# A change to a kernel

A Trainium2 kernel in Tile for eight cores. Each change is traced through the code before it is run; then its result is given, and at the end why.

## The inputs

From the reference program:

~~~python
D_MODEL = 1024
BATCH = 1
SEQ = 512
DEPTH = 1
CHUNK = 64
QUERY_BLOCK = 128
HEAD_DIM = 64
SB_HEADS = 8
RW_HEADS = 8
BRANCH_WIDTH = 512
N_BRANCHES = 2
DECAY_LORA = 64
ICLR_LORA = 64
GATE_LORA = 160
D_FF = 2816
CONV_WIDTH = 3
NORM_EPS = 1e-6
GN_EPS = 64e-5
SB_COLS = 3 * BRANCH_WIDTH
RW_COLS = 3 * BRANCH_WIDTH + DECAY_LORA + ICLR_LORA + GATE_LORA
GATE_COLS = N_BRANCHES * D_MODEL
IN_COLS = SB_COLS + RW_COLS + GATE_COLS
kernel_name = "stickbreak_rwkv7_gated_hybrid"
_drawn_inputs = setup_float32
def setup_float32(seed: int = 0) -> dict:
    key = jax.random.key(0)
    ks = jax.random.split(key, 26)
    L = DEPTH
    def nrm(k, shape, scale):
        return scale * jax.random.normal(k, shape, jnp.float32)
    def gain(k, shape):
        return 1.0 + 0.02 * jax.random.normal(k, shape, jnp.float32)
    return {
        "x": jax.random.normal(ks[0], (BATCH, SEQ, D_MODEL), jnp.float32),
        "attn_norm_g": gain(ks[1], (L, D_MODEL)),
        "w_in": nrm(ks[2], (L, D_MODEL, IN_COLS), D_MODEL ** -0.5),
        "q_norm_g": gain(ks[3], (L, HEAD_DIM)),
        "k_norm_g": gain(ks[4], (L, HEAD_DIM)),
        "rwkv_shift_mu": jax.random.uniform(ks[5], (L, RW_COLS), jnp.float32),
        "decay_base": jax.random.uniform(ks[6], (L, BRANCH_WIDTH), jnp.float32, minval=-6.0, maxval=1.0),
        "decay_up": nrm(ks[7], (L, DECAY_LORA, BRANCH_WIDTH), 0.5 * DECAY_LORA ** -0.5),
        "iclr_base": jax.random.uniform(ks[8], (L, BRANCH_WIDTH), jnp.float32, minval=-1.0, maxval=1.0),
        "iclr_up": nrm(ks[9], (L, ICLR_LORA, BRANCH_WIDTH), 0.5 * ICLR_LORA ** -0.5),
        "out_gate_up": nrm(ks[10], (L, GATE_LORA, BRANCH_WIDTH), GATE_LORA ** -0.5),
        "key_k": 0.85 + 0.02 * jax.random.normal(ks[11], (L, BRANCH_WIDTH), jnp.float32),
        "key_a": gain(ks[12], (L, BRANCH_WIDTH)),
        "bonus_rk": nrm(ks[13], (L, RW_HEADS, HEAD_DIM), 0.1),
        "group_norm_w": gain(ks[14], (L, BRANCH_WIDTH)),
        "group_norm_b": nrm(ks[15], (L, BRANCH_WIDTH), 0.02),
        "branch_gate_b": nrm(ks[16], (L, N_BRANCHES, D_MODEL), 0.02),
        "w_branch": nrm(ks[17], (L, N_BRANCHES, BRANCH_WIDTH, D_MODEL), BRANCH_WIDTH ** -0.5),
        "w_out": nrm(ks[18], (L, D_MODEL, D_MODEL), D_MODEL ** -0.5),
        "ffn_norm_g": gain(ks[19], (L, D_MODEL)),
        "w_ffn_up": nrm(ks[20], (L, D_MODEL, 2 * D_FF), D_MODEL ** -0.5),
        "ffn_conv_w": nrm(ks[21], (L, CONV_WIDTH, 2 * D_FF), CONV_WIDTH ** -0.5),
        "ffn_conv_b": nrm(ks[22], (L, 2 * D_FF), 0.02),
        "w_ffn_down": nrm(ks[23], (L, D_FF, D_MODEL), D_FF ** -0.5),
    }
def setup_float32(seed=0):
    import zlib
    import numpy as np
    out = dict(_drawn_inputs(seed))
    spreads = {}
    factors = {'attn_norm_g': 3.549,
     'q_norm_g': 200.0,
     'k_norm_g': 200.0,
     'decay_up': 7.688,
     'key_k': 200.0,
     'key_a': 8.0,
     'group_norm_w': 185.15,
     'group_norm_b': 191.933,
     'branch_gate_b': 8.0,
     'ffn_norm_g': 21.847,
     'ffn_conv_b': 22.493}
    for name, (base, spread) in spreads.items():
        noise = np.random.default_rng([zlib.crc32(name.encode()), seed]).standard_normal(out[name].shape)
        drawn = base * np.exp(spread * noise) if base else spread * noise
        out[name] = __import__('jax').numpy.asarray(drawn.astype(out[name].dtype))
    for name, factor in factors.items():
        out[name] = (out[name] * factor).astype(out[name].dtype)
    return out
def setup_inputs():
    return {k: jnp.asarray(v).astype(jnp.bfloat16) for k, v in setup_float32(0).items()}
~~~

## The kernel

This version passes the check below. Parts that the changes do not touch are left out, as marked.

~~~python
from contextlib import ExitStack
import numpy as np
import ml_dtypes
import concourse.bass as bass
import concourse.tile as tile
from concourse import mybir
GROUPS = [list(range(8))]
AF = mybir.ActivationFunctionType
ALU = mybir.AluOpType
BF = mybir.dt.bfloat16
F32 = mybir.dt.float32
NORM_EPS = 1e-6
GN_EPS = 64e-5
DECAY_SCALE = float(np.exp(-0.5))
NEG = -1.0e30
WARM0 = 7
# ... lines 17 to 28 stand in the diff
    return {
        "x": (None, c, None),
        "decay_base": (None, c),
        "decay_up": (None, None, c),
        "iclr_base": (None, c),
        "iclr_up": (None, None, c),
        "out_gate_up": (None, None, c),
        "key_k": (None, c),
        "key_a": (None, c),
        "bonus_rk": (None, c, None),
        "group_norm_w": (None, c),
        "group_norm_b": (None, c),
        "branch_gate_b": (None, None, c),
        "w_ffn_down": (None, c, None),
    }
def _const_tables():
    i = np.arange(128)
    p, s = i[:, None], i[None, :]
    eye = (p == s).astype(np.float32)
    blk = lambda m: (p // m == s // m)
    t = {}
    t["ident"] = eye
    t["bd"] = blk(64).astype(np.float32)
    su = ((p < s) & blk(64)).astype(np.float32)
    iu = ((p <= s) & blk(64)).astype(np.float32)
    t["su64iu64"] = np.concatenate([su, iu], 1)
    t["ident2"] = 2 * eye
    t["nident2"] = -2 * eye
    t["ones"] = np.ones((128, 128))
    t["cent"] = eye - blk(64) / 64.0
    t["sl8su8"] = np.concatenate([(p > s) & blk(8), (p < s) & blk(8)], 1).astype(np.float32)
    for m in (16, 32):
        t["m%d" % m] = np.concatenate([(p >= s) & blk(m), (p <= s) & blk(m)], 1).astype(np.float32)
    t["maskneg"] = np.where(s > p, 0.0, NEG)
    t["ntri"] = -(p >= s).astype(np.float32)
    sel = np.zeros((128, 2, 64), np.float32)
    for h in range(2):
        sel[64 * h + np.arange(64), h, np.arange(64)] = 1
    t["sel"] = sel.reshape(128, 128)
    names = list(t)
    off, o = {}, 0
    for n in names:
        if n == "su64iu64":
            off["EARLY"] = o
# ... lines 73 to 79 stand in the diff
    nc = tc.nc
    V, A, G, T = nc.vector, nc.scalar, nc.gpsimd, nc.tensor
    mm = T.matmul
    pid = nc.sync.partition_id()
    ctab, coff, ptab = _const_tables()
    cdram = nc.inline_tensor(ctab, name="ctab")
    pdram = nc.inline_tensor(ptab, name="ptab")
    NCT = ctab.shape[1]
    NC1 = coff["EARLY"]
    with ExitStack() as es:
        P = es.enter_context(tc.sbuf_pool(name="sb", bufs=1))
        WK = es.enter_context(tc.sbuf_pool(name="wk", bufs=2))
        es2 = ExitStack()
        PR = es2.enter_context(tc.psum_pool(name="pr", bufs=4))
        PB = es2.enter_context(tc.psum_pool(name="pb", bufs=3))
        es.enter_context(tc.manual_schedule(engines={mybir.EngineType.Activation, mybir.EngineType.SP, mybir.EngineType.PE, mybir.EngineType.DVE, mybir.EngineType.Pool}))
        def ps(name):
            return PR.tile([128, 512], F32, name=name, tag="bank")
# ... lines 98 to 100 left out
            return PB.tile([128, 512], F32, name=name, tag="bank")
# ... lines 102 to 107 left out
        nc.sync.dma_start(out=xs[:], in_=ins["x"][0])
        rg8 = P.tile([8, 128], BF, name="rg8")
        nc.sync.dma_start(out=rg8[:], in_=ins["attn_norm_g"][0].rearrange("(k p) -> k p", p=128))
# ... lines 111 to 115 left out
            return ct[:, o:o + w] if o < NC1 else ct2[:, o - NC1:o - NC1 + w]
        ident = C("ident")
        wi = ins["w_in"][0].rearrange("(k p) c -> p k c", p=128)
        mu = ins["rwkv_shift_mu"]
        w_wa = P.tile([128, 8, 128], BF, name="w_wa")
        nc.sync.dma_start(out=w_wa[:], in_=wi[:, :, 3072:3200])
        rb = P.tile([4, 128], BF, name="rb")
        ra = P.tile([10, 64], BF, name="ra")
        w_rw = P.tile([128, 3, 8, 64], BF, name="w_rw")
        dup_w = P.tile([128, 64], BF, name="dup_w")
        nc.sync.dma_start(out=ra[0:3, :], in_=mu[0, 0:1536].rearrange("(i c) -> i c", i=3)[:, bass.ds(pid * 64, 64)])
        rows = ("decay_base", "iclr_base", "key_k", "key_a", "bonus_rk", "group_norm_w", "group_norm_b")
        one = P.tile([128, 512], BF, name="one")
        G.memset(one[:], 1.0)
# ... lines 130 to 139 stand in the diff
        G.memset(epsg[:], GN_EPS)
        rst = P.tile([128, 256], F32, name="rst")
        G.memset(rst[:], 1.0)
        G.memset(rst[:].rearrange("p (c t) -> p c t", t=64)[:, :, 0:1], 0.0)
        zero = P.tile([128, 128], BF, name="zero")
        G.memset(zero[:], 0.0)
        zero128 = zero[:]
        pwm = pl("pwm")
        for i in range(WARM0):
            mm(pwm[:], one[:, 0:128], one[:], start=True, stop=True)
        SET6, SET2, SET24, SET0 = "natural_log_exp_and_others", "sigmoid_and_others", "softplus", "exp_and_others"
        A.preload_act_table_set(SET6)
        junk = P.tile([64, 1024], BF, name="junk", tag="nla")
        ss = P.tile([64, 1], F32, name="ss")
        A.activation(junk[:], xs[:], AF.Square, accum_out=ss[:])
        rs1 = P.tile([64, 1], F32, name="rs1")
        A.activation(rs1[:], ss[:], AF.Ln, scale=1.0 / 1024, bias=epsn[0:64, :])
        A.activation(rs1[:], rs1[:], AF.Exp, scale=-0.5)
        A.preload_act_table_set(SET2)
        hn = P.tile([64, 1024], BF, name="hn", tag="nlb")
        V.tensor_scalar(hn[:], xs[:], rs1[:], None, ALU.mult)
        pg8 = pb("pg8")
        T.transpose(pg8[:].bitcast(BF)[:, 0:8], rg8[:], ident[0:8, 0:8])
        cG = P.tile([128, 8], F32, name="cG")
        V.tensor_copy(out=cG[:], in_=pg8[:].bitcast(BF)[:, 0:8])
        hl = P.tile([128, 8, 64], BF, name="hl")
        pt = ps("pt")
# ... lines 167 to 181 stand in the diff
        nc.sync.dma_start(out=w_rw[:, 1], in_=wi[:, :, bass.ds(pid * 64 + 2048, 64)])
        nc.sync.dma_start(out=dup_w[0:64, :], in_=ins["decay_up"][0])
# ... lines 184 to 191 stand in the diff
            T.transpose(pxb[:, k, :], xs[:, 128 * k:128 * k + 128], ident[0:64, 0:64])
        xT = P.tile([128, 8, 64], BF, name="xT")
        A.copy(xT[:], pxb)
        for i in range(WARM0B):
            mm(pwm[:], one[:, 0:128], one[:], start=True, stop=True)
        pc = ps("pc")
        T.transpose(pc[:].bitcast(BF)[:, 0:4], rb[:], ident[0:4, 0:4])
        cB = P.tile([128, 4], F32, name="cB")
        V.tensor_copy(out=cB[:], in_=pc[:].bitcast(BF)[:, 0:4])
        omB = P.tile([128, 3], F32, name="omB")
        V.tensor_scalar(omB[:], cB[:, 0:3], -1.0, 1.0, ALU.mult, ALU.add)
        qkg = P.tile([128, 1], F32, name="qkg")
        V.tensor_copy(out=qkg[:], in_=cB[:, 3:4])
        V.tensor_scalar(qkg[0:64, :], cB[0:64, 3:4], 0.125, None, ALU.mult)
# ... lines 206 to 218 left out
        nc.sync.dma_start(out=ogu[:, 0, :], in_=ins["out_gate_up"][0, 0:128, :])
        nc.sync.dma_start(out=ogu[64:96, 1, :], in_=ins["out_gate_up"][0, 128:160, :])
        rc = P.tile([34, 128], BF, name="rc")
        G.memset(rc[:], 0.0)
        nc.sync.dma_start(out=rc[8:10, :], in_=ins["branch_gate_b"][0])
        nc.sync.dma_start(out=rc[0:8, :], in_=ins["ffn_norm_g"][0].rearrange("(k p) -> k p", p=128))
        cw = ins["ffn_conv_w"][0].rearrange("t (h f) -> t h f", h=2)
        cbb = ins["ffn_conv_b"].rearrange("o (h f) -> o h f", h=2)
        for i in range(3):
            n = 128 if i < 2 else 96
            for t in range(3):
                nc.sync.dma_start(out=rc[10 + i * 6 + 2 * t:12 + i * 6 + 2 * t, 0:n], in_=cw[t, :, bass.ds(pid * 352 + 128 * i, n)])
            nc.sync.dma_start(out=rc[28 + 2 * i:30 + 2 * i, 0:n], in_=cbb[0, :, bass.ds(pid * 352 + 128 * i, n)])
        w_br = P.tile([128, 8, 1024], BF, name="w_br", tag="w_br")
        for n in range(2):
            nc.sync.dma_start(out=w_br[64 * n:64 * n + 64], in_=ins["w_branch"][0, n].rearrange("(h c) d -> c h d", c=64))
        w_o = P.tile([128, 8, 1024], BF, name="w_o", tag="w_o")
        nc.sync.dma_start(out=w_o[:], in_=ins["w_out"][0].rearrange("(k p) d -> p k d", p=128))
        w_up = P.tile([128, 2, 8, 352], BF, name="w_up")
        wu = ins["w_ffn_up"][0].rearrange("(k p) (h f) -> p k h f", p=128, h=2)
        for h in range(2):
            nc.sync.dma_start(out=w_up[:, h], in_=wu[:, :, h, bass.ds(pid * 352, 352)])
# ... lines 241 to 247 stand in the diff
                mm(dst, w[:, k, :], H[:, :, k, :], start=k == 0, stop=k == 7)
        def proj_packed(dst, w):
            for k in range(8):
                for h in range(2):
                    mm(dst[64 * h:64 * h + 64, 0:256], w[:, k, :], H[:, 4 * h:4 * h + 4, k, :], start=k == 0, stop=k == 7)
        j2 = lambda t: t[:].rearrange("p (j t) -> p j t", j=2)
        c4 = lambda t: t[:].rearrange("p j (c t) -> p (j c) t", t=64)
        def two(ap, n):
            return ap.unsqueeze(1).to_broadcast([128, 2, n])
        def v256(p):
            return p[:].rearrange("p (j c) -> p j c", j=2)
        def v128(p, o=0):
            return p[:, o:o + 256].rearrange("p (j c) -> p j c", j=2)
        cA = P.tile([128, 10], F32, name="cA")
# ... lines 262 to 264 left out
        pca = ps("pca")
        for h in range(2):
            mm(pca[64 * h:64 * h + 64, 0:10], ra[:], ident[0:10, 0:10], start=True, stop=True)
        V.tensor_copy(out=cA[:], in_=pca[:, 0:10])
        V.tensor_scalar(omA[:], cA[:, 0:3], -1.0, 1.0, ALU.mult, ALU.add)
        V.tensor_scalar(omKA[:], KA, -1.0, 1.0, ALU.mult, ALU.add)
# ... lines 271 to 274 left out
        def r_wa():
            pwa = [ps("pwa0"), ps("pwa1")]
# ... lines 277 to 279 left out
            for kh in range(2):
                for h in range(2):
                    for k in range(4 * kh, 4 * kh + 4):
                        mm(pwa[h][:, 0:256], w_wa[:, k, :], H[:, 4 * h:4 * h + 4, k, :], start=k == 0, stop=k == 7)
            for h in range(2):
                c = slice(256 * h, 256 * h + 256)
                A.activation(a[:, 256 * h + 1:256 * h + 257], pwa[h][:, 0:256], AF.Copy, scale=cB[:, 0:1])
                V.scalar_tensor_tensor(r.xwa[:, c], pwa[h][:, 0:256], omB[:, 0:1], a[:, c], ALU.mult, ALU.add)
            for h in range(2):
                c = slice(256 * h, 256 * h + 256)
                A.activation(r.xwa[0:64, c], r.xwa[0:64, c], AF.Tanh)
        def r_k():
            r.pk = ps("prk")
            proj_packed(r.pk, w_rw[:, 1])
        def shift_a(pp, i):
            a = WK.tile([128, 257], F32, name="shp", tag="shp")
            G.memset(a[0:64, 0:1], 0.0)
            A.activation(a[:, 1:257], pp[:, 0:256], AF.Copy, scale=cA[:, i:i + 1])
            A.activation(a[64:128, 0:1], pp[0:64, 255:256], AF.Copy, scale=cA[0:64, i:i + 1])
            return a
        def shift_v(pp, i, a, out):
            V.scalar_tensor_tensor(out, pp[:, 0:256], omA[:, i:i + 1], a[:, 0:256], ALU.mult, ALU.add)
        def r_ksh():
# ... lines 303 to 308 left out
        def r_u():
            pu = ps("pu")
            for h in range(2):
                mm(pu[64 * h:64 * h + 64, 0:256], dup_w[0:64, :], r.xwa[0:64, 256 * h:256 * h + 256], start=True, stop=True)
            pic = ps("pic")
# ... lines 314 to 320 left out
            V.tensor_tensor_scan(r.ls[:], rst[:], r.sg[:], 0.0, ALU.mult, ALU.add)
# ... lines 322 to 324 left out
            A.activation(r.ksq[:], r.xk[:], AF.Square, scale=KK)
            A.preload_act_table_set(SET6)
        def r_r():
            r.pr = ps("prr")
            proj_packed(r.pr, w_rw[:, 0])
        def r_n():
            pn = ps("pn")
# ... lines 332 to 334 left out
        def r_v():
            r.pv = pb("prv")
            proj_packed(r.pv, w_rw[:, 2])
        def r_E():
            A.activation(r.rn[:], r.rn[:], AF.Ln)
            A.activation(r.rn[:], r.rn[:], AF.Exp, scale=-0.5)
# ... lines 341 to 343 left out
            A.activation(E3[:], r.lm[:], AF.Exp, scale=-DECAY_SCALE)
            A.activation(E1[:], r.ls[:], AF.Exp, scale=DECAY_SCALE)
            A.activation(E2[:], r.ls[:], AF.Exp, scale=-DECAY_SCALE)
            r.a = shift_a(r.pr, 0)
# ... lines 348 to 360 left out
            G.tensor_scalar(fk[:], r.ic[:], KA, omKA[:], ALU.mult, ALU.add)
            r.k2 = P.tile([128, 256], F32, name="k2")
            G.tensor_tensor(r.k2[:], r.xk[:], fk[:], ALU.mult)
            shift_v(r.pr, 0, r.a, r.xr[:])
            r.E1, r.E2 = E1, E2
        def r_E2():
            V.tensor_tensor(r.AR[:, :, 128:256], j2(r.xr), j2(r.E2), ALU.mult)
            V.tensor_tensor(r.Kt[:], j2(r.k2), j2(r.E1), ALU.mult)
        def r_X():
# ... lines 370 to 372 left out
        def r_G():
            E4 = r.E2[:].rearrange("p (c t) -> p c t", t=64)[:, :, 63:64]
            e4b = E4.to_broadcast([128, 4, 64])
# ... lines 376 to 381 left out
            G.tensor_tensor(r.Dg[:], ident[0:64, 0:64].unsqueeze(1).to_broadcast([64, 8, 64]), e4s[:].unsqueeze(2).to_broadcast([64, 8, 64]), ALU.mult)
# ... lines 383 to 387 left out
        def r_A1():
            pa = [pl("pa0"), ps("pa1")]
            for j in range(2):
                for h in range(2):
                    hs = slice(64 * h, 64 * h + 64)
                    mm(pa[h][:, 128 * j:128 * j + 128], r.AR[hs, j, 0:128], r.Bt[hs, j, :], start=True, stop=True)
            for j in range(2):
                for h in range(2):
                    hs = slice(64 * h, 64 * h + 64)
                    mm(pa[h][:, 256 + 128 * j:384 + 128 * j], r.Bt[hs, j, :], r.AR[hs, j, 0:128], start=True, stop=True)
            msk = C("sl8su8").rearrange("p (u c) -> p u c", u=2).unsqueeze(2).to_broadcast([128, 2, 2, 128])
            for h in range(2):
# ... lines 400 to 402 left out
                G.tensor_tensor(it[:], n8[:, 1], two(ident, 128), ALU.add)
                r.INT[h], r.N8[h] = it, n8
            r.pb = pa
        def r_nb():
            for h in (1, 0):
# ... lines 408 to 410 left out
                G.tensor_tensor(gt[:], nt[:], two(ident, 128), ALU.subtract)
                r.GT[h] = gt
        def r_A2():
            p = [ps("pb%d" % h) for h in range(2)]
            for j in range(2):
                for h in range(2):
                    hs = slice(64 * h, 64 * h + 64)
# ... lines 418 to 422 left out
        def r_nk():
            p = [ps("pkm%d" % h) for h in range(2)]
            for j in range(2):
                for h in range(2):
                    hs = slice(64 * h, 64 * h + 64)
# ... lines 428 to 433 left out
        def r_s(h):
            p = ps("s%d" % h)
# ... lines 436 to 441 left out
            V.tensor_tensor(t[:].rearrange("p j (u c) -> p (j u) c", u=2), p[:].rearrange("p (a c) -> p a c", c=128), ident.unsqueeze(1).to_broadcast([128, 4, 128]), ALU.add)
            r.IS[h] = t
        def r_q(h):
            p = ps("q%d" % h)
# ... lines 446 to 452 left out
            V.tensor_tensor(iq[:], v[:, :, 128:256], two(C("ident2"), 128), ALU.add)
# ... lines 454 to 456 left out
        def r_x8(h):
            p = ps("x8%d" % h)
# ... lines 459 to 466 left out
        def r_tok():
            pat = ps("pat")
            patb = pat[:].bitcast(BF)[:, 0:256].rearrange("p (j c) -> p j c", j=2)
            for j in range(2):
                T.transpose(patb[:, j, :], r.AR[:, j, 0:128], ident)
            pp = ps("ptv")
# ... lines 473 to 480 left out
        def r_z(m, h):
            p = ps("z%d" % h)
# ... lines 483 to 488 left out
        def r_x(m, h):
            last = m == 32
            p = ps("xn%d" % h)
# ... lines 492 to 502 left out
            else:
                for u in (slice(0, 128), slice(128, 256)):
                    V.tensor_tensor(y[:, :, u], v[:, :, u], two(C("m%d" % m)[:, u], 128), ALU.mult)
            r.X[h] = y
        def r_av():
            pp = ps("pav")
# ... lines 509 to 514 left out
        def r_tk():
            pp = ps("ptm")
            tk = P.tile([128, 2, 2, 128], BF, name="tk")
            v = pp[:].bitcast(BF)[:, 0:512].rearrange("p (a j c) -> p a j c", a=2, j=2)
            for a, src in ((0, r.Bh), (1, r.Kh)):
                for j in range(2):
                    T.transpose(v[:, a, j, :], src[:, j, :], ident)
# ... lines 522 to 524 left out
        def r_qq(h):
            p = ps("qq%d" % h)
# ... lines 527 to 532 left out
        def r_ee(h):
            p = ps("ee%d" % h)
            v = v128(p)
            for j in range(2):
                mm(v[:, j, :], ident, r.Rt[h][:, j, :], start=True, stop=False)
# ... lines 538 to 541 left out
        def r_wp(h):
            p = ps("wp%d" % h)
            v = v128(p)
            for j in range(2):
                mm(v[:, j, :], ident, r.Q[h][:, j, :], start=True, stop=False)
# ... lines 547 to 552 left out
        def r_kv():
            r.pm = [ps("mg0"), ps("mg1")]
            for i in range(4):
                h, j = i // 2, i % 2
                for c in range(2):
                    cs = slice(64 * c, 64 * c + 64)
                    o = 256 + 64 * i
                    mm(r.pm[c][0:64, o:o + 64], r.Kk[cs, j, 64 * h:64 * h + 64], r.Vt[cs, j, 64 * h:64 * h + 64], start=i == 0, stop=True, skip_group_check=True)
        def r_mg():
            for i in range(4):
                h, j = i // 2, i % 2
                for c in range(2):
                    cs = slice(64 * c, 64 * c + 64)
                    p = r.pm[c]
                    mm(p[0:64, 64 * i:64 * i + 64], r.WP[h][cs, j, 0:64], r.Bk[cs, j, 64 * h:64 * h + 64], start=False, stop=True, skip_group_check=True)
            for i in range(4):
                h, j = i // 2, i % 2
                for c in range(2):
                    cs = slice(64 * c, 64 * c + 64)
                    p = r.pm[c]
                    o = 256 + 64 * i
                    mm(p[0:64, o:o + 64], r.Bk[cs, j, 64 * h:64 * h + 64], r.WP[h][cs, j, 64:128], start=False, stop=True, skip_group_check=True)
            for c in range(2):
# ... lines 576 to 578 left out
                V.tensor_tensor(mt[:], p[0:64, 0:256].rearrange("p (i c) -> p i c", c=64), r.Dg[:].rearrange("p (i c) t -> p i c t", c=2)[:, :, c, :], ALU.add)
                A.copy(gg[:], p[0:64, 256:512].rearrange("p (i c) -> p i c", c=64))
                r.MT[c], r.GG[c] = mt, gg
        def r_y1():
            r.py = pl("py")
            for h in range(2):
                hs = slice(64 * h, 64 * h + 64)
                for j in range(2):
                    mm(r.py[hs, 128 * j:128 * j + 128], r.Vt[:, j, hs], r.NK[h][:, j, 128:256], start=j == 0, stop=True, skip_group_check=True)
        def r_qt():
            pq = ps("pqt")
# ... lines 590 to 596 left out
            for h in range(2):
                hs = slice(64 * h, 64 * h + 64)
                for j in range(2):
                    mm(r.py[hs, 128 * j:128 * j + 128], r.WP[h][:, j, 64:128], r.NB[h][:, j, :], start=False, stop=True, skip_group_check=True)
        r.St = [None] * 8
        def r_ch(ch):
# ... lines 603 to 606 left out
            else:
                p = ps("chain")
                mm(p[0:64, 0:64], r.MT[c][:, i, :], r.St[ch][:], start=True, stop=True)
                V.tensor_tensor(t[:], p[0:64, 0:64], r.GG[c][:, i, :], ALU.add)
            r.St[ch + 1] = t
            nx = ch
            if nx > 0:
                h, j, c = nx // 4, (nx // 2) % 2, nx % 2
                hs = slice(64 * h, 64 * h + 64)
                mm(r.py[hs, 128 * j + 64 * c:128 * j + 64 * c + 64], r.St[nx][:], r.QT[:, 64 * nx:64 * nx + 64], start=False, stop=True, skip_group_check=True)
        def r_bo():
            brkm = P.tile([128, 128], BF, name="brkm")
            G.tensor_scalar(brkm[:], C("bd"), BRK, None, ALU.mult)
            pbo = ps("pbo")
            mm(pbo[:, 0:256], brkm[:], r.rk[:], start=True, stop=True)
            r.t1 = P.tile([128, 256], F32, name="t1", tag="lm")
            V.tensor_tensor(r.t1[:], pbo[:, 0:256], r.xv[:], ALU.mult)
            r.t2 = P.tile([128, 256], F32, name="t2", tag="rn")
            G.tensor_scalar(r.t2[:], r.t1[:], GB, None, ALU.add)
            G.tensor_tensor(r.t2[:], r.t2[:], s.gate[:], ALU.mult)
        def r_fin():
            mm(r.py[64:128, 192:256], r.St[7][:], r.QT[:, 448:512], start=False, stop=True, skip_group_check=True)
            r.pg1 = pb("ppg1")
            proj_half(r.pg1[:], w_pg[:, 1], 0)
            ysq = P.tile([128, 256], BF, name="ysq")
            A.activation(ysq[:], r.py[:, 0:256], AF.Square)
# ... lines 633 to 641 stand in the diff
            yn = P.tile([128, 256], F32, name="yn", tag="kk")
            V.tensor_tensor(rg[:], rg[:], s.gwg[:], ALU.mult)
            V.tensor_tensor(yn[:], r.py[:, 0:256], rg[:], ALU.mult)
            r.orw = P.tile([128, 512], BF, name="orw")
# ... lines 646 to 651 stand in the diff
            V.tensor_scalar(eg[:], p[:], s.cC[:, 9:10], -80.0, ALU.add, ALU.max)
            A.activation(eg[:], eg[:], AF.Exp, scale=-1.0)
            A.activation(eg[:], eg[:], AF.Ln, bias=1.0)
            A.activation(s.gsd[:, :, 1, :], eg[:].rearrange("p (r t) -> p r t", r=8), AF.Exp, scale=-1.0)
        def proj_half(dst, w, half):
            for k in range(4 * half, 4 * half + 4):
                mm(dst, w[:, k, :], H[:, :, k, :], start=k == 0, stop=k == 7)
        def s_qkP():
            s.pqk = pb("pqk")
            proj_full(s.pqk[:], w_sb)
        def s_qkA():
            s.qks = P.tile([128, 512], BF, name="qks", tag="qks")
            A.activation(s.qks[:], s.pqk[:], AF.Square)
            s.qk0 = P.tile([128, 512], F32, name="qk0")
            A.activation(s.qk0[:], s.pqk[:], AF.Copy, scale=qkg[:])
        def s_nrm():
            pms = pb("pms")
            mm(pms[:], C("bd"), s.qks[:], start=True, stop=True)
            s.qr = P.tile([128, 512], F32, name="qr", tag="qr")
            A.activation(s.qr[:], pms[:], AF.Ln, scale=1.0 / 64, bias=epsn[:])
            A.activation(s.qr[:], s.qr[:], AF.Exp, scale=-0.5)
        def s_qT():
            s.qT = P.tile([64, 512], BF, name="qT")
            G.tensor_tensor(s.qT[:], s.qk0[0:64, :], s.qr[0:64, :], ALU.mult)
        def s_kT():
            s.kT = P.tile([64, 512], BF, name="kT")
            G.tensor_tensor(s.kT[:], s.qk0[64:128, :], s.qr[64:128, :], ALU.mult)
        def shift_full(pp, rows, c, out):
            a = WK.tile([128, 513], F32, name="shf", tag="shf")
            b = WK.tile([128, 512], F32, name="shg", tag="shg", bufs=1)
            G.memset(a[rows, 0:1], 0.0)
            A.activation(a[rows, 1:513], pp[rows, :], AF.Copy, scale=cB[rows, c:c + 1])
            A.activation(b[rows, :], pp[rows, :], AF.Copy, scale=omB[rows, c:c + 1])
            G.tensor_tensor(out, a[rows, 0:512], b[rows, :], ALU.add)
        def s_vg(half):
# ... lines 687 to 689 left out
            if half == 1:
                s.vTs = P.tile([64, 512], BF, name="vTs", tag="vTs")
                A.copy(s.vTs[:], s.pg1[0:64, :])
                s.xg1 = P.tile([128, 512], F32, name="xg1", tag="xg1")
                shift_full(s.pg1, slice(64, 96), 2, s.xg1[64:96, :])
        def s_g(half):
# ... lines 696 to 698 left out
            if half == 1:
                s.xg0 = P.tile([128, 512], F32, name="xg0", tag="xg0")
                shift_full(s.pg0, slice(0, 128), 1, s.xg0[:])
        def s_vS():
            pvs = pb("pvs")
            pvv = pvs[:].bitcast(BF)[:, 0:256].rearrange("p (s c) -> p s c", s=4)
            for st in range(4):
                T.transpose(pvv[:, st, :], s.vTs[:, 128 * st:128 * st + 128], ident[0:64, 0:64])
            s.vS = P.tile([128, 4, 64], BF, name="vS")
            A.copy(s.vS[:], pvv)
        def s_zz():
            s.za, s.zb, s.zc = pb("za"), pb("zb"), pb("zc")
            s.zT = [s.za[:], s.zb[:, 0:384], s.zc[:, 0:256], s.zb[:, 384:512]]
            for b in range(4):
                mm(s.zT[b], s.kT[:, 128 * b:128 * b + 128], s.qT[:, 128 * b:512], start=b < 3, stop=True, skip_group_check=b == 3)
                mm(s.zT[b][:, 0:128], ident, C("maskneg"), start=False, stop=True, skip_group_check=True)
# ... lines 715 to 718 left out
        def s_sp():
# ... lines 720 to 727 left out
        def s_C(i):
            nl = s.nl
            if i == 0:
                s.u1 = P.tile([128, 256], F32, name="u1s")
                s.u0 = P.tile([128, 384], F32, name="u0s")
                G.tensor_tensor(s.u1[:, 128:256], nl[2][:, 128:256], nl[3], ALU.add)
                G.tensor_copy(out=s.u1[:, 0:128], in_=nl[2][:, 0:128])
                G.tensor_tensor(s.u0[:, 128:384], nl[1][:, 128:384], s.u1[:], ALU.add)
                G.tensor_copy(out=s.u0[:, 0:128], in_=nl[1][:, 0:128])
            b, w, src = [(3, 0, nl[3]), (2, 1, nl[3]), (2, 0, nl[2]), (1, 1, s.u1[:]), (1, 0, nl[1]), (0, 0, nl[0]), (0, 1, s.u0[:])][i]
            mm(s.zT[b][:, 128 * w:], s.nones[:] if w else s.tri[:], src, start=False, stop=True, skip_group_check=True)
        def s_e():
# ... lines 740 to 742 left out
            A.activation(wb[:], s.zb[:], AF.Exp)
            A.activation(wc[:], s.zc[:, 0:256], AF.Exp)
            A.activation(wa[:], s.za[:], AF.Exp)
            A.preload_act_table_set(SET6)
            s.wT = [wa[:], wb[:, 0:384], wc[:], wb[:, 384:512]]
        def s_av():
            po = pb("po")
            for b in range(4):
                mm(po[0:64, 128 * b:512], s.vS[:, b, :], s.wT[b], start=b == 0, stop=b == 3)
            s.osb = P.tile([64, 512], BF, name="osb", tag="vTs")
            V.tensor_copy(out=s.osb[:], in_=po[0:64, :])
        def s_cc():
            pcc = ps("pcc")
            T.transpose(pcc[:].bitcast(BF)[:, 0:34], rc[:], ident[0:34, 0:34])
            s.cC = P.tile([128, 34], F32, name="cC")
            V.tensor_copy(out=s.cC[:], in_=pcc[:].bitcast(BF)[:, 0:34])
            s.hb = P.tile([128, 2], F32, name="hb")
            V.tensor_scalar(s.hb[:], s.cC[:, 8:10], 0.5, None, ALU.mult)
            s.gsl = P.tile([128, 2, 512], BF, name="gsl")
            s.gsd = P.tile([128, 8, 2, 64], BF, name="gsd", tag="gsd")
        def gate_out(n, p):
            A.activation(s.gsl[:, n, :], p[:], AF.Tanh, scale=0.5, bias=s.hb[:, n:n + 1])
            G.tensor_scalar(s.gsd[:, :, n, :], s.gsl[:, n, :].rearrange("p (r t) -> p r t", r=8), 0.5, 0.5, ALU.mult, ALU.add)
        def s_pg0(half):
            if half == 0:
                s.ppg0 = pb("ppg0")
            proj_half(s.ppg0[:], w_pg[:, 0], half)
            if half == 1:
                s.ug = P.tile([128, 512], F32, name="ug", tag="ug")
                A.copy(s.ug[:], s.ppg0[:])
        def s_t0():
            A.preload_act_table_set(SET0)
            t0 = P.tile([128, 512], BF, name="t0")
            A.activation(t0[:], s.xg0[:], AF.Tanh, scale=0.5)
            t1g = P.tile([128, 512], BF, name="t1g")
            A.activation(t1g[64:96, :], s.xg1[64:96, :], AF.Tanh, scale=0.5)
            gate_out(0, s.ug)
            s.sg0 = P.tile([128, 512], BF, name="sg0")
            s.sg1 = P.tile([128, 512], BF, name="sg1")
            G.tensor_scalar(s.sg0[:], t0[:], 0.5, 0.5, ALU.mult, ALU.add)
            G.tensor_scalar(s.sg1[64:96, :], t1g[64:96, :], 0.5, 0.5, ALU.mult, ALU.add)
        def s_gate():
            pgt = pb("pgt")
            for h in range(2):
                o = pgt[64 * h:64 * h + 64, 0:256]
                mm(o, ogu[:, 0, :], s.sg0[:, 256 * h:256 * h + 256], start=True, stop=False)
                mm(o, ogu[64:96, 1, :], s.sg1[64:96, 256 * h:256 * h + 256], start=False, stop=True)
            s.gate = P.tile([128, 256], F32, name="gate", tag="E3")
            V.tensor_copy(out=s.gate[:], in_=pgt[:, 0:256])
            s.gwg = P.tile([128, 256], F32, name="gwg", tag="ls")
            G.tensor_scalar(s.gwg[:], s.gate[:], GW, None, ALU.mult)
# ... lines 794 to 825 stand in the diff
        for g in range(2):
            gs = slice(4 * g, 4 * g + 4)
            V.tensor_tensor(pr[:, gs].rearrange("p c n t -> p c (n t)"), ups[g], GA[:, gs].rearrange("p c n t -> p c (n t)"), ALU.mult)
            V.tensor_tensor(mx[:, gs], pr[:, gs, 0, :], pr[:, gs, 1, :], ALU.add)
            for i in range(2):
                for oc in range(4 * i, 4 * i + 4):
                    for k in range(4 * g, 4 * g + 4):
                        mm(p2[i][:, 64 * (oc % 4):64 * (oc % 4) + 64], w_o[:, k, 128 * oc:128 * oc + 128], mx[:, k, :], start=oc % 4 == 0 and k == 0, stop=True, skip_group_check=True)
        for i in range(2):
            gs = slice(4 * i, 4 * i + 4)
            V.tensor_tensor(x2[:, gs], p2[i][:, 0:256].rearrange("p (c t) -> p c t", c=4), xT[:, gs], ALU.add)
            A.activation(xsq[:, gs], x2[:, gs], AF.Square)
        pm = ps("pm")
        for k in range(8):
            mm(pm[:, 0:64], C("ones"), xsq[:, k, :], start=k == 0, stop=k == 7)
        r2 = P.tile([128, 64], F32, name="r2")
        A.activation(r2[:], pm[:, 0:64], AF.Ln, scale=1.0 / 1024, bias=epsn[:])
        A.activation(r2[:], r2[:], AF.Exp, scale=-0.5)
        A.preload_act_table_set("silu_and_others")
        x2g = P.tile([128, 8, 64], F32, name="x2g", tag="xg0")
# ... lines 846 to 860 stand in the diff
        es2.close()
        PF = es.enter_context(tc.psum_pool(name="pf", bufs=6))
        PD = es.enter_context(tc.psum_pool(name="pd", bufs=2))
# ... lines 864 to 871 stand in the diff
            for k in ks:
                mm(pf[i][hf][0:n, c:c + 256], w_up[:, hf, k, 128 * i:128 * i + n], H2[:, 4 * hh:4 * hh + 4, k, :], start=k == 0, stop=k == 7)
        cc = es.enter_context(tc.collective(replica_groups=GROUPS, shared_outs=[ex[:]], sems=8))
        for i, hf in ((0, 0), (0, 1), (1, 0)):
            up(0, i, hf, range(4))
        for hh in range(2):
            c = 256 * hh
            for i in range(3):
                n = 128 if i < 2 else 96
                uu = [None] * 2
                for hf in range(2):
                    p = pf[i][hf]
                    up(hh, i, hf, range(4 if hh == 0 and 2 * i + hf < 3 else 0, 8))
                    c0 = 10 + 6 * i + hf
                    u = WK.tile([128, 256], F32, name="u%d" % hf, tag="u%d" % hf)
                    A.activation(u[0:n, :], p[0:n, c:c + 256], AF.Identity, scale=cC[0:n, c0 + 4:c0 + 5], bias=cC[0:n, 28 + 2 * i + hf:29 + 2 * i + hf])
                    for d in (1, 2):
                        lo = d if hh == 0 else 0
                        V.scalar_tensor_tensor(u[0:n, lo:256], p[0:n, c + lo - d:c + 256 - d], cC[0:n, c0 + 4 - 2 * d:c0 + 5 - 2 * d], u[0:n, lo:256], ALU.mult, ALU.add)
                    uu[hf] = u
                sl = WK.tile([128, 256], F32, name="sl", tag="sl")
                A.activation(sl[0:n, :], uu[0][0:n, :], AF.Silu)
                G.tensor_tensor(act[0:n, i, c:c + 256], sl[0:n, :], uu[1][0:n, :], ALU.mult)
        pds = [PD.tile([128, 512], F32, name="pd", tag="d") for _ in range(2)] + [PF.tile([128, 512], F32, name="pd", tag="f") for _ in range(6)]
        pds += [PD.tile([128, 512], F32, name="pd", tag="d") for _ in range(2)] + [PF.tile([128, 512], F32, name="pd", tag="f") for _ in range(2)]
        def down(q):
            for c in range(2):
                p = pds[2 * q + c]
                cs = slice(512 * c, 512 * c + 512)
                ts = slice(128 * q, 128 * q + 128)
                mm(p[:], place[:, ts], x2t[:, cs], start=True, stop=False)
                for i in range(3):
# ... lines 904 to 920 stand in the diff
        finish(0)
        down(3)
        finish(1)
        finish(2)
        finish(3)
~~~

## The check

Each version is built for the chip and then run in the instruction-level simulator with its race detector on. The run must end, and the outputs must be finite and agree with the reference within bounds. A version can fail by a data race, a semaphore race, a deadlock, NaN or inf, wrong values, a read of memory that it has not written, or a refusal by the build. The simulator fills memory that was never written with NaN and refuses most reads of bytes that still belong to an earlier tile. Tile gives a tile its slot at its first write; tiles of one tag take their slots in the order in which the code first writes them, while other ready work may be reordered; a deadlock over slots is found when the kernel is built.

## Change 1, to the kernel above

~~~diff
--- before.py
+++ after.py
@@ -17,12 +17,12 @@
 WARM0B = 14
 WARM1 = 4
 WARM2 = 2
-WARM3 = 7
+WARM3 = 1
 ORDER = """
 r_wa r_k r_ksh r_u r_r r_n r_v s_qkP r_E s_qkA r_A1 s_pg0:0
 r_s:0 r_s:1 s_pg0:1 s_nrm r_nb r_q:0 r_q:1 r_X s_vg:0 s_qT s_kT r_x8:0 r_x8:1 s_vg:1 r_E2 r_tok r_z:16:0 r_z:16:1 s_g:0 r_A2 r_x:16:0 r_x:16:1 s_g:1 r_nk r_z:32:0 r_z:32:1 s_vS s_zz r_G
 r_av r_x:32:0 r_x:32:1 s_sp s_cc r_tk r_qq:0 r_qq:1 s_t0 r_kv r_ee:0 r_ee:1 s_C:0 r_wp:0 r_wp:1 s_C:1 r_mg r_y1 r_qt
-r_ch:0 r_ch:1 s_C:2 r_ch:2 s_C:3 r_ch:3 s_C:4 r_ch:4 s_C:5 r_ch:5 s_C:6 s_e s_gate r_ch:6 r_bo s_av x_O r_fin x_R r_eg x_G
+r_ch:0 r_ch:1 s_C:2 r_ch:2 s_C:3 r_ch:3 s_C:4 r_ch:4 s_C:5 r_ch:5 s_C:6 s_e s_gate r_ch:6 r_bo s_av x_O r_fin r_up x_R r_eg x_G
 """
 def input_shard_spec():
     c = ("core_a", "core_b", "hbm")
@@ -73,7 +73,7 @@
         off[n] = (o, t[n].shape[1])
         o += t[n].shape[1]
     full = np.concatenate([t[n] for n in names], 1).astype(ml_dtypes.bfloat16)
-    place = np.zeros((64, 960), np.float32)
+    place = np.zeros((128, 960), np.float32)
     place[np.arange(64), 448 + np.arange(64)] = 1
     return full, off, place.astype(ml_dtypes.bfloat16)
 def kernel(tc, ins, outs):
@@ -130,10 +130,13 @@
         G.memset(rb[:], 0.0)
         epsn = P.tile([128, 1], F32, name="epsn")
         G.memset(epsn[:], NORM_EPS)
-        G.dma_start(out=rb[0:2, :], in_=mu[0, 1536:1792].rearrange("(k p) -> k p", p=128))
+        H = P.tile([128, 8, 8, 64], BF, name="H", tag="H")
+        es1 = ExitStack()
+        cc1 = es1.enter_context(tc.collective(replica_groups=GROUPS, shared_outs=[H[:]], sems=2))
+        nc.sync.dma_start(out=rb[0:2, :], in_=mu[0, 1536:1792].rearrange("(k p) -> k p", p=128))
         for i in range(7):
-            G.dma_start(out=ra[3 + i:4 + i, :], in_=ins[rows[i]][0, 0:1, :] if i == 4 else ins[rows[i]][0:1, :])
-        G.dma_start(out=rb[2:3, 64:96], in_=mu[0:1, 1792:1824])
+            nc.sync.dma_start(out=ra[3 + i:4 + i, :], in_=ins[rows[i]][0, 0:1, :] if i == 4 else ins[rows[i]][0:1, :])
+        nc.sync.dma_start(out=rb[2:3, 64:96], in_=mu[0:1, 1792:1824])
         nc.sync.dma_start(out=rb[3:4, 0:64], in_=ins["q_norm_g"][0:1, :])
         nc.sync.dma_start(out=rb[3:4, 64:128], in_=ins["k_norm_g"][0:1, :])
         epsg = P.tile([128, 1], F32, name="epsg")
@@ -167,15 +170,14 @@
         ptb = pt[:].bitcast(BF)[:, 0:512].rearrange("p (k t) -> p k t", k=8)
         for k in range(8):
             T.transpose(ptb[:, k, :], hn[:, 128 * k:128 * k + 128], ident[0:64, 0:64])
-        H = P.tile([128, 8, 8, 64], BF, name="H", tag="H")
-        def gather(dst, src, make):
-            with tc.collective(replica_groups=GROUPS, shared_outs=[dst[:]], sems=2) as cc:
-                for i in range(2):
-                    ks = slice(4 * i, 4 * i + 4)
-                    make(ks)
-                    inc = cc.remote_dma_broadcast_einops(dst[:, :, ks, :].rearrange("p r k t -> p r (k t)"), src[:, ks, :].rearrange("p k t -> p (k t)"), remote_sem=cc.sems[i], repeat="R p f -> S p R f")
-                    cc.wait_inc(cc.sems[i], inc, acquire=[dst[:, :, ks, :]])
-        gather(H, hl, lambda ks: V.tensor_tensor(hl[:, ks], ptb[:, ks], cG[:, ks].unsqueeze(2).to_broadcast([128, 4, 64]), ALU.mult))
+        def gather(cc, dst, src, make):
+            for i in range(2):
+                ks = slice(4 * i, 4 * i + 4)
+                make(ks)
+                inc = cc.remote_dma_broadcast_einops(dst[:, :, ks, :].rearrange("p r k t -> p r (k t)"), src[:, ks, :].rearrange("p k t -> p (k t)"), remote_sem=cc.sems[i], repeat="R p f -> S p R f")
+                cc.wait_inc(cc.sems[i], inc, acquire=[dst[:, :, ks, :]])
+        gather(cc1, H, hl, lambda ks: V.tensor_tensor(hl[:, ks], ptb[:, ks], cG[:, ks].unsqueeze(2).to_broadcast([128, 4, 64]), ALU.mult))
+        es1.close()
         def hold(tile_ap, src_ap):
             G.tensor_copy(out=tile_ap, in_=src_ap)
         hold(w_rw[0:1, 1, 0, 0:1], hl[0:1, 7, 0:1])
@@ -184,8 +186,7 @@
         nc.sync.dma_start(out=dup_w[64:128, :], in_=ins["iclr_up"][0])
         for i in (0, 2):
             nc.sync.dma_start(out=w_rw[:, i], in_=wi[:, :, bass.ds(pid * 64 + (1536 + 512 * i), 64)])
-        OB = P.tile([128, 8, 128], BF, name="OB")
-        V.memset(OB[:], 0.0)
+        OB = P.tile([128, 8, 64], BF, name="OB")
         px = ps("px")
         pxb = px[:].bitcast(BF)[:, 0:512].rearrange("p (k t) -> p k t", k=8)
         for k in range(8):
@@ -241,7 +242,7 @@
         w_dn = P.tile([128, 3, 1024], BF, name="w_dn")
         nc.sync.dma_start(out=w_dn[:, 0:2, :], in_=ins["w_ffn_down"][0, 0:256, :].rearrange("(k p) d -> p k d", p=128))
         nc.sync.dma_start(out=w_dn[0:96, 2, :], in_=ins["w_ffn_down"][0, 256:352, :])
-        place = P.tile([64, 512], BF, name="place")
+        place = P.tile([128, 512], BF, name="place")
         nc.sync.dma_start(out=place[:], in_=pdram[:, bass.ds(448 - pid * 64, 512)])
         def proj_full(dst, w):
             for k in range(8):
@@ -633,9 +634,6 @@
             pv = ps("pv")
             mm(pv[:, 0:256], C("bd"), ysq[:], start=True, stop=True)
             proj_half(r.pg1[:], w_pg[:, 1], 1)
-            pw2 = ps("pw2")
-            for i in range(WARM3):
-                mm(pw2[:], one[:, 0:128], one[:], start=True, stop=True)
             rg = P.tile([128, 256], F32, name="rg", tag="sg")
             A.activation(rg[:], pv[:, 0:256], AF.Ln, scale=1.0 / 64, bias=epsg[:])
             A.activation(rg[:], rg[:], AF.Exp, scale=-0.5)
@@ -646,6 +644,19 @@
             for h in range(2):
                 hs = slice(64 * h, 64 * h + 64)
                 V.tensor_tensor(r.orw[64:128, 256 * h:256 * h + 256], yn[hs, :], r.t2[hs, :], ALU.add)
+        def up_branch(n):
+            ns = slice(64 * n, 64 * n + 64)
+            for g in range(2):
+                for c in range(4):
+                    oc = 4 * g + c
+                    for k in range(8):
+                        mm(r.ups[g][:, c, ns], w_br[ns, k, 128 * oc:128 * oc + 128], OB[ns, k, :], start=n == 0 and c == 0 and k == 0, stop=True, skip_group_check=True)
+        def r_up():
+            r.ups = [ps("up0")[:].rearrange("p (c f) -> p c f", c=4), ps("up1")[:].rearrange("p (c f) -> p c f", c=4)]
+            pw2 = ps("pw2")
+            for i in range(WARM3):
+                mm(pw2[:], one[:, 0:128], one[:], start=True, stop=True)
+            up_branch(0)
         def r_eg():
             p = r.pg1
             eg = P.tile([128, 512], F32, name="eg", tag="ug")
@@ -794,32 +805,25 @@
         GA = P.tile([128, 8, 2, 64], BF, name="GA")
         def x_O():
             r.cc = es3.enter_context(tc.collective(replica_groups=GROUPS, shared_outs=[OB[:], GA[:]], sems=3))
-            send(0, OB[0:64, :, 0:64], s.osb[:].rearrange("p (r t) -> p r t", r=8), "R p S t -> S p R t")
+            send(0, OB[0:64], s.osb[:].rearrange("p (r t) -> p r t", r=8), "R p S t -> S p R t")
         def send(i, dst, src, pat):
             inc = r.cc.remote_dma_broadcast_einops(dst, src, remote_sem=r.cc.sems[i], rearrange=pat)
             r.cc.wait_inc(r.cc.sems[i], inc, acquire=[dst])
         es3 = ExitStack()
         def x_R():
-            send(1, OB[64:128, :, 64:128], r.orw[64:128, :].rearrange("p (r t) -> p r t", r=8), "R p S t -> S p R t")
+            send(1, OB[64:128], r.orw[64:128, :].rearrange("p (r t) -> p r t", r=8), "R p S t -> S p R t")
         def x_G():
             send(2, GA[:].rearrange("p r n t -> p r (n t)"), s.gsd[:].rearrange("p r n t -> p r (n t)"), "R p S f -> S p R f")
             es3.close()
-        steps = {f.__name__: f for f in (r_wa, r_k, r_ksh, r_u, r_r, r_n, r_v, r_E, r_E2, r_X, r_G, r_A1, r_nb, r_A2, r_nk, r_s, r_q, r_x8, r_tok, r_z, r_x, r_av, r_tk, r_qq, r_ee, r_wp, r_kv, r_mg, r_y1, r_qt, r_ch, r_bo, r_fin, r_eg, s_qkP, s_qkA, s_nrm, s_qT, s_kT, s_vg, s_g, s_vS, s_zz, s_sp, s_C, s_e, s_av, s_cc, s_pg0, s_t0, s_gate, x_O, x_R, x_G)}
+        steps = {f.__name__: f for f in (r_wa, r_k, r_ksh, r_u, r_r, r_n, r_v, r_E, r_E2, r_X, r_G, r_A1, r_nb, r_A2, r_nk, r_s, r_q, r_x8, r_tok, r_z, r_x, r_av, r_tk, r_qq, r_ee, r_wp, r_kv, r_mg, r_y1, r_qt, r_ch, r_bo, r_fin, r_up, r_eg, s_qkP, s_qkA, s_nrm, s_qT, s_kT, s_vg, s_g, s_vS, s_zz, s_sp, s_C, s_e, s_av, s_cc, s_pg0, s_t0, s_gate, x_O, x_R, x_G)}
         for step in ORDER.split():
             name, *args = step.split(":")
             steps[name](*[int(a) for a in args])
         cC = s.cC
         pr = P.tile([128, 8, 2, 64], BF, name="pr", tag="gsd")
         mx = P.tile([128, 8, 64], BF, name="mx", tag="xk")
-        ups = []
-        for g in range(2):
-            p = ps("up")
-            v = p[:].rearrange("p (c f) -> p c f", c=4)
-            for c in range(4):
-                oc = 4 * g + c
-                for k in range(8):
-                    mm(v[:, c, :], w_br[:, k, 128 * oc:128 * oc + 128], OB[:, k, :], start=k == 0, stop=k == 7)
-            ups.append(v)
+        up_branch(1)
+        ups = r.ups
         p2 = [ps("p2"), ps("p2")]
         x2 = P.tile([128, 8, 64], F32, name="x2", tag="qr")
         xsq = P.tile([128, 8, 64], BF, name="xsq", tag="n80")
@@ -846,15 +850,17 @@
         V.tensor_tensor(x2g[:], x2[:], cC[:, 0:8].unsqueeze(2).to_broadcast([128, 8, 64]), ALU.mult)
         h2 = P.tile([128, 8, 64], BF, name="h2", tag="n81")
         H2 = P.tile([128, 8, 8, 64], BF, name="H2", tag="H")
-        gather(H2, h2, lambda ks: V.tensor_tensor(h2[:, ks], x2g[:, ks], r2[:].unsqueeze(1).to_broadcast([128, 4, 64]), ALU.mult))
+        with tc.collective(replica_groups=GROUPS, shared_outs=[H2[:]], sems=2) as cc2:
+            gather(cc2, H2, h2, lambda ks: V.tensor_tensor(h2[:, ks], x2g[:, ks], r2[:].unsqueeze(1).to_broadcast([128, 4, 64]), ALU.mult))
         x2b = P.tile([128, 8, 64], BF, name="x2b", tag="is0")
         A.copy(x2b[:], x2[:])
         pxt = ps("pxt")
         pxv = pxt[:].bitcast(BF)
         for k in range(8):
             T.transpose(pxv[0:64, 128 * k:128 * k + 128], x2b[:, k, :], ident)
-        x2t = P.tile([64, 1024], BF, name="x2t", tag="xg1")
-        V.tensor_copy(out=x2t[:], in_=pxv[0:64, :])
+        x2t = P.tile([128, 1024], BF, name="x2t", tag="xg1")
+        G.memset(x2t[64:128, :], 0.0)
+        V.tensor_copy(out=x2t[0:64, :], in_=pxv[0:64, :])
         pwm = ps("pwm2")
         for i in range(WARM1):
             mm(pwm[:], x2b[:, 0:2, :].rearrange("p k t -> p (k t)"), one[:], start=True, stop=True)
@@ -864,8 +870,8 @@
         act = P.tile([128, 3, 512], BF, name="act")
         pf = [[PF.tile([128, 512], F32, name="pf", tag="f") for hf in range(2)] for i in range(3)]
         part = P.tile([128, 4, 1024], BF, name="part", tag="w_br")
-        ex = P.tile([64, 8, 8, 256], BF, name="ex", tag="w_o")
-        sh = [P.tile([64, 256], BF, name="sh%d" % q) for q in range(4)]
+        ex = P.tile([128, 8, 8, 128], BF, name="ex", tag="w_o")
+        sh = [P.tile([128, 128], BF, name="sh%d" % q) for q in range(4)]
         def up(hh, i, hf, ks):
             n = 128 if i < 2 else 96
             c = 256 * hh
@@ -904,17 +910,17 @@
                     n = 128 if i < 2 else 96
                     mm(p[:], act[0:n, i, ts], w_dn[0:n, i, cs], start=False, stop=i == 2)
                 copy2(1 if q == 0 else c, part[:, q, cs], p[:])
-            inc = cc.remote_dma_broadcast_einops(ex[:, q], part[:, q], remote_sem=cc.sems[q], rearrange="R (S p) (f n) -> S (p f) R n", sizes={"S": 8, "f": 4})
+            inc = cc.remote_dma_broadcast_einops(ex[:, q], part[:, q], remote_sem=cc.sems[q], rearrange="R (S p) (f n) -> S (p f) R n", sizes={"S": 8, "f": 8})
             cc.wait_inc(cc.sems[q], inc, acquire=[ex[:, q]])
         def finish(q):
             p = pds[8 + q]
             for r in range(8):
-                mm(p[0:64, 0:256], ident[0:64, 0:64], ex[:, q, r, :], start=r == 0, stop=r == 7)
-            V.tensor_copy(out=sh[q][:], in_=p[0:64, 0:256])
+                mm(p[:, 0:128], ident, ex[:, q, r, :], start=r == 0, stop=r == 7)
+            V.tensor_copy(out=sh[q][:], in_=p[:, 0:128])
             fin = ex[:, 4 + q]
             inc = cc.remote_dma_broadcast_einops(fin, sh[q][:], remote_sem=cc.sems[4 + q], repeat="R p f -> S p R f")
             cc.wait_inc(cc.sems[4 + q], inc, acquire=[fin])
-            nc.sync.dma_start(out=outs[0][0, 128 * q:128 * q + 128, :].rearrange("(r t) (f n) -> (t f) r n", r=8, f=4), in_=fin)
+            nc.sync.dma_start(out=outs[0][0, 128 * q:128 * q + 128, :].rearrange("(r t) (f n) -> (t f) r n", r=8, f=8), in_=fin)
         down(0)
         down(1)
         down(2)
~~~

### Trace

1. Hunks, in order.
- WARM3 goes from 7 to 1; `r_up` enters ORDER between `r_fin` and `x_R`.
- The `place` table grows to 128 rows.
- `H` and its collective (`cc1`, 2 sems) open earlier; the `rb`/`ra` loads move from Pool to `nc.sync`.
- `gather` takes a collective; `es1.close()` follows the first gather.
- `OB` becomes [128, 8, 64], with no memset.
- The `place` tile becomes [128, 512].
- `pw2` leaves `r_fin`; `up_branch` and `r_up` are added, with `up0`, `up1`, `pw2` in tag "bank".
- `x_O`/`x_R` destinations become `OB[0:64]` and `OB[64:128]`; `up_branch(1)` replaces the old `ups` loop.
- `cc2` wraps the H2 gather; `x2t` becomes [128, 1024].
- `ex` becomes [128, 8, 8, 128], `sh` [128, 128], f=8; `finish` uses 128 partitions.

2. Moved loads. `G.memset(rb[:], 0.0)` precedes `nc.sync.dma_start(out=rb[0:2, :] ...)`. Pool and SP are different queues, but both accesses go through tile `rb`, so Tile places the wait. These are plain bf16 copies. The Trainium skill's DMA page gives plain copies to SP or ACT and keeps cast and accumulate for Pool, so the new issuer is legal. `ra[3+i]` gets 64 columns for i = 0, 3 and 6 alike, rows 3, 6 and 9.

3. Early `cc1`. Could a peer write `H` while its bytes hold something else? `H` is the first tile written under tag "H"; `H2` comes much later, so nothing earlier occupies the slot. The two sends still follow `make(ks)`, for ks 0:4 on sems[0] and 4:8 on sems[1]. Each has `cc.wait_inc(cc.sems[i], inc, acquire=[dst[:, :, ks, :]])`, and `es1.close()` comes before the first projection reads `H`. Between open and close stand loads, memsets, transposes and the norm, none touching `H`. The collective `r.cc` is likewise held open across several steps. No semaphore is shared between two live counts here.

4. `OB` without memset: is any byte read unwritten? The old block-diagonal form needed zeros in [0:64, :, 64:128] and [64:128, :, 0:64]. The new shape has no such columns. `send(0, OB[0:64], ...)` writes 64 partitions × 8 × 64 from `osb` [64, 8, 64], and `send(1, OB[64:128], ...)` fills the other half the same way. `up_branch(0)` reads only `OB[0:64, k, :]` for k 0..7, and `up_branch(1)` only the upper half. Every byte read has a writer.

5. Is `OB[0:64]` read before it arrives? `x_O` stands before `r_fin` in ORDER and ends in `r.cc.wait_inc(r.cc.sems[0], inc, acquire=[OB[0:64]])`; `r_up` comes later. The collective is still open, yet reading an acquired part of an open collective is also what `finish` does with `ex[:, q]`. Peers writing the upper half touch partitions 64–127 only. For the upper half, `x_R` acquires `OB[64:128]` before `up_branch(1)`, after `x_G` closes the stack.

6. Can the new PE wait form a cycle across cores? PE stops in `r_up` until all eight cores have sent `osb`. That send needs `s_av`, placed ahead of `x_O`, and nothing from `r_up`. After `r_up`, `x_R` needs `orw`, whose last PE inputs are in `r_fin` (`pv`, the final `py` product) and `r_bo`, all earlier in PE order. No cycle.

7. Accumulation bits. `start=n == 0 and c == 0 and k == 0` fires once per bank. M is 128, so it clears the 2 KiB bank over all four quadrants. First trip: g=0, c=0, k=0 writes columns 0:64; k=1..7 add. At c=1, k=0 columns 128:192 have clear bits and are overwritten, then added to. Last of n=0: g=1, c=3, columns 384:448. For n=1, c=0, k=0 writes columns 64:128, still clear, so it overwrites; c=3 ends at 448:512. As the Trainium skill's PSUM page states, a matmul without the first flag overwrites where the bit is clear. All 512 columns are filled, with branch 0 at f 0:64 and branch 1 at 64:128, matching `GA`'s n order.

8. Row tiles. n=0 uses rows 0–63 and n=1 rows 64–127 into the same banks, and different row tiles of one tiling mode may not write one bank × quadrant at once. The order is up0/n0 (32 matmuls), up1/n0 (32), up0/n1 (32), up1/n1 (32). At the switch, the neighbours are up1 (n=0) and up0 (n=1), different banks; 32 matmuls separate the two uses of each bank. The Trainium skill's TensorE page says MATMULs start and end in program order, so the up0/n0 group ends no later than the up1/n0 matmuls that follow it. Overlap of the last up1/n0 with the first up0/n1 lands in separate banks.

9. Slots of "bank", 4. First writes from `r_fin` on: `pv`, `pw2`, `up0`, `up1`, then `p2`, `p2`, `pm`, `pxt`, `pwm2`. With up0 and up1 held through `x_R`, `r_eg`, `x_G`, the two `p2` need the slots of `pv` (read by the Ln in `r_fin`) and `pw2` (never read, freed after its one matmul). `pm` can take the slot of up0 or up1, both released by the `pr` products ahead of it. `r_eg` reads `pg1`, from the other pool. Four suffice. The printed text leaves out `pl`'s body, which this change does not touch.

10. `place` and `x2t`. `pdram` rows 64–127 are zero; start 448 − 64·pid runs from 448 to 0, and 448+512 = 960 fits. `x2t` has 2048 bytes per partition, equal to `xg1`. A zero in `place` does not excuse a read of unwritten memory, but `G.memset(x2t[64:128, :], 0.0)` covers the upper half and the copy covers `x2t[0:64]`. Pool writes SBUF, which is legal. The sum therefore equals the old one.

11. Reduce layout. `part[:, q]` is [128, 1024]: S=8, p=16, f=8, n=128, so (p f)=128, R=8, n=128, equal to `ex[:, q]`. For q=0, r=0..7, `mm(p[:, 0:128], ident, ex[:, q, r, :])` sums into 128 × 128, start at 0 and stop at 7. `sh` and `ex[:, 4+q]` are [128, 128] and [128, 8, 128]. The output splits rows as r=8, t=16 and columns as f=8, n=128, with partition t·8+f, the same order as the sender's p·8+f. q=3 uses `ex[:, 7]` and sems[7], inside 8. `ex` now takes 16,384 bytes per partition, the size of `w_o`, so space shrinks. Runs are 256 bytes, a cost in speed only.

12. `cc2` opens immediately before the H2 gather and closes after both acquires, the former lifetime. `H`'s last reads, in `r_fin` and earlier, precede it by data.

13. No fault survives. The riskiest new access is the PE read of `OB[0:64]` inside the open collective, closed by the acquire in `send` under `x_O`; next is the shared bank across row tiles, closed by the g loop inside n. The forecast is a pass; doubt remains over the builder's treatment of the long-lived collectives.

Verdict before the run: it passes the check (chance of passing: 83 in 100).

### Result

The version failed with a data race.

~~~text
concourse.bass_interp.WorkerRaceCondition: Worker process crashed during simulation: 2 (exit code 1), 3 (exit code 1), 6 (exit code 1), 7 (exit code 1)
Worker 2 raised bass_rust.PsumBankConflict: PSUM bank conflict (core 1): PE WRITE(up0_928) and the earlier PE WRITE(up0_928) both use PSUM bank 4, partitions 0-31, and nothing orders them: the earlier instruction is PE instruction #743 and engine PE is only synchronized with PE instructions through #669. PSUM collision: two Tensor Engine matmuls from different row tiles (stationary operands at SBUF partitions 0 and 64, tiling mode 64x128) write the same PSUM bank quadrant (partitions 0-127 and 0-127) without ordering. The PE array runs different row tiles of one tiling mode concurrently; on tr [cut]
Prior Instruction I-963 :  PE Matmult out=[dt.float32@up0_928_set+384:[[512, 128], [1, 64]]] in=[dt.bfloat16@OB_195_set+448:[[512, 64], [1, 64]], dt.bfloat16@w_br_261_set+7552:[[8192, 64], [1, 128]]] start_tensor_calc=False stop_tensor_calc=True tile_size=(64, 128) tile_position=(0, 0) ldweights=False  layer=timed_kernel
Current Instruction I-1007 :  PE Matmult wait:S[DMAHOSTGEN1_88]>=32 out=[dt.float32@up0_928_set+64:[[512, 128], [1, 64]]] in=[dt.bfloat16@OB_195_set+32768:[[512, 64], [1, 64]], dt.bfloat16@w_br_261_set+524288:[[8192, 64], [1, 128]]] start_tensor_calc=False stop_tensor_calc=True tile_size=(64, 128) tile_position=(64, 0) ldweights=False  layer=timed_kernel
Prior Instruction Traceback:
File "kernel.py", line 821, in kernel
steps[name](*[int(a) for a in args])
File "kernel.py", line 659, in r_up
up_branch(0)
File "kernel.py", line 653, in up_branch
mm(r.ups[g][:, c, ns], w_br[ns, k, 128 * oc:128 * oc + 128], OB[ns, k, :], start=n == 0 and c == 0 and k == 0, stop=True, skip_group_check=True)
E
~~~

## Trying a fix

The message, cut after "on tr", says that on core 1 two PE writes to `up0_928`, bank 4, come unordered from stationary rows 0 and 64. The prior one, I-963, PE instruction #743, has output +384, `OB` +448 and `w_br` +7552 = 7·1024 + 384: n=0, g=0, c=3, k=7. The current one, I-1007, has output +64, `OB` +32768 and `w_br` +524288: n=1, g=0, c=0, k=0. PE is synchronized only through #669. The change's `mm(r.ups[g][:, c, ns], ...)` gives both branches each g bank; the intervening `up1` matmuls are no wait, and disjoint columns do not help. `up1` has the same slip. A repair must keep the two row tiles in different banks. Each branch has 8·64 = 512 columns, exactly one bank, so indexing banks by n needs no extra bank or wait.

~~~diff
--- before.py
+++ after.py
@@ -647,11 +647,9 @@
         def up_branch(n):
             ns = slice(64 * n, 64 * n + 64)
-            for g in range(2):
-                for c in range(4):
-                    oc = 4 * g + c
-                    for k in range(8):
-                        mm(r.ups[g][:, c, ns], w_br[ns, k, 128 * oc:128 * oc + 128], OB[ns, k, :], start=n == 0 and c == 0 and k == 0, stop=True, skip_group_check=True)
+            for oc in range(8):
+                for k in range(8):
+                    mm(r.ups[n][:, oc, :], w_br[ns, k, 128 * oc:128 * oc + 128], OB[ns, k, :], start=oc == 0 and k == 0, stop=True, skip_group_check=True)
         def r_up():
-            r.ups = [ps("up0")[:].rearrange("p (c f) -> p c f", c=4), ps("up1")[:].rearrange("p (c f) -> p c f", c=4)]
+            r.ups = [ps("up0")[:].rearrange("p (c t) -> p c t", c=8), ps("up1")[:].rearrange("p (c t) -> p c t", c=8)]
             pw2 = ps("pw2")
             for i in range(WARM3):
@@ -830,5 +828,6 @@
         for g in range(2):
             gs = slice(4 * g, 4 * g + 4)
-            V.tensor_tensor(pr[:, gs].rearrange("p c n t -> p c (n t)"), ups[g], GA[:, gs].rearrange("p c n t -> p c (n t)"), ALU.mult)
+            for n in range(2):
+                V.tensor_tensor(pr[:, gs, n, :], ups[n][:, gs, :], GA[:, gs, n, :], ALU.mult)
             V.tensor_tensor(mx[:, gs], pr[:, gs, 0, :], pr[:, gs, 1, :], ALU.add)
             for i in range(2):
~~~

Rows 0–63 now write only `up0` and rows 64–127 only `up1`. One start per bank clears its bits, and later output blocks overwrite before adding. The products take `[:, gs, n, :]`, so layout and values stay the same. The bank count is unchanged, though `up1` is first written after `x_G`; both `p2` tiles still fit, and `pm` follows the product reads. The main doubt is a second fault in the unreached reduction or the long-lived collectives. Chance of passing: 80 in 100.

The patched version passed the check.

The run confirms the separation by branch, and the whole patched version passes in the simulator; it was not run on a chip. This cures the fault: `up0` and `up1` each meet one row tile, with no order added. "A repair must keep the two row tiles in different banks" is too strong: a wait covering the first branch's last writes would also do. The patch gives up two joint products for four.

## Why change 1 failed

The deciding rule is in the Trainium skill's PSUM page: different row tiles may not write one bank at the same time, and software must order them. For these products the original kernel contracted all 128 partitions, so they had one row tile.

On a chip the hazard is real in kind. Here 32 `up1` matmuls on the first row tile lie between, at least 800 ns at the TensorE page's 25 ns floor, so actual overlap looks unlikely; not run.

The trace in hindsight. Step 8 went wrong. It found the exact pair, counted the 32 matmuls between correctly, and closed the question with "MATMULs start and end in program order"; step 13 repeated "closed by the g loop inside n". It assumed that queue order counts as the ordering required between row tiles.

It does not: the PSUM page leaves that synchronisation to software, and records that two writes from different row tiles of one tiling mode into one bank × quadrant were measured to raise the collision. The two pages do not conflict: in-order starts and ends make this distant pair look harmless, but they are not the synchronisation that the PSUM page asks for, and the message does not accept queue order in its place.

Distance was weighed where a wait should have been named. The patched version needs none there, since no bank is shared between the two row tiles.

To carry over. When a change splits a contraction into partition halves, list the row tile of every matmul that writes each PSUM bank. Where two row tiles of one tiling mode write the same 32-partition quadrant of a bank, name the semaphore wait or explicit drain that covers the last write of the first, or give each row tile its own bank; queue order and matmuls in between do not count for the check.
